# Staging the S5 output-matrix powers in dense tiles, with ScalarE spreading them into the padded layout, and reordering the lambda and q/k norm steps

A Trainium2 kernel in raw Bass, reviewed for correctness before it was run.

## The reference

~~~python
import math
import jax, jax.numpy as jnp
from jax import lax
import numpy as np
D_MODEL = 1024
BATCH = 1
SEQ = 256
DEPTH = 1
CHUNK = 64
Q_BLOCK = 128
SSM_WIDTH = D_MODEL // 2
SSM_GROUP = 16
SSM_GROUPS = SSM_WIDTH // SSM_GROUP
SSM_STATE = 64
ATT_HEADS = 4
ATT_SUB_DIM = 64
ATT_V_DIM = 2 * ATT_SUB_DIM
ATT_QK_WIDTH = ATT_HEADS * 2 * ATT_SUB_DIM
ATT_V_WIDTH = ATT_HEADS * ATT_V_DIM
IN_WIDTH = SSM_WIDTH + 2 * ATT_QK_WIDTH + ATT_V_WIDTH + 2 * D_MODEL
N_EXPERTS = 32
TOP_K = 4
D_EXPERT = D_MODEL
SWIGLU_ALPHA = 1.702
SWIGLU_LIMIT = 7.0
MOE_BLOCK = 256
RMS_EPS = 1e-6
kernel_name = "hybrid_s5_diffattn_moe_block"
def rms_norm(x, g):
    xf = x.astype(jnp.float32)
    y = xf * lax.rsqrt(jnp.mean(xf * xf, axis=-1, keepdims=True) + RMS_EPS)
    return (y * g.astype(jnp.float32)).astype(x.dtype)
def _complex_linear_combine(left, right):
    a1r, a1i, b1r, b1i = left
    a2r, a2i, b2r, b2i = right
    ar = a2r * a1r - a2i * a1i
    ai = a2r * a1i + a2i * a1r
    br = a2r * b1r - a2i * b1i + b2r
    bi = a2r * b1i + a2i * b1r + b2i
    return (ar, ai, br, bi)
def s5_branch(u, a_re, a_im, log_dt, b_re, b_im, c_re, c_im, d_skip, w_glu, b_glu):
    f32 = jnp.float32
    bsz, seq, _ = u.shape
    ug = u.astype(f32).reshape(bsz, seq, SSM_GROUPS, SSM_GROUP)
    dt = jnp.exp(log_dt.astype(f32))[:, None]
    lr = a_re.astype(f32)
    li = a_im.astype(f32)
    mag = jnp.exp(lr * dt)
    abar_r = mag * jnp.cos(li * dt)
    abar_i = mag * jnp.sin(li * dt)
    den = lr * lr + li * li
    nr = abar_r - 1.0
    ni = abar_i
    coef_r = (nr * lr + ni * li) / den
    coef_i = (ni * lr - nr * li) / den
    br_ = b_re.astype(f32)
    bi_ = b_im.astype(f32)
    bbar_r = coef_r[..., None] * br_ - coef_i[..., None] * bi_
    bbar_i = coef_r[..., None] * bi_ + coef_i[..., None] * br_
    inp_r = jnp.einsum('blgh,gph->blgp', ug, bbar_r)
    inp_i = jnp.einsum('blgh,gph->blgp', ug, bbar_i)
    a_r = jnp.broadcast_to(abar_r, inp_r.shape)
    a_i = jnp.broadcast_to(abar_i, inp_i.shape)
    _, _, st_r, st_i = lax.associative_scan(
        _complex_linear_combine, (a_r, a_i, inp_r, inp_i), axis=1)
    y = (jnp.einsum('blgp,ghp->blgh', st_r, c_re.astype(f32))
         - jnp.einsum('blgp,ghp->blgh', st_i, c_im.astype(f32))
         + d_skip.astype(f32).reshape(SSM_GROUPS, SSM_GROUP) * ug)
    y = jax.nn.gelu(y.reshape(bsz, seq, SSM_WIDTH))
    y = y * jax.nn.sigmoid(y @ w_glu.astype(f32) + b_glu.astype(f32))
    return y.astype(u.dtype)
def diff_attention(q, k, v, q_g, k_g, lq1, lk1, lq2, lk2, subln_g, lambda_init):
    f32 = jnp.float32
    bsz, seq, _ = q.shape
    q = rms_norm(q.reshape(bsz, seq, ATT_HEADS, 2, ATT_SUB_DIM), q_g)
    k = rms_norm(k.reshape(bsz, seq, ATT_HEADS, 2, ATT_SUB_DIM), k_g)
    v = v.reshape(bsz, seq, ATT_HEADS, ATT_V_DIM)
    lam = (jnp.exp(jnp.sum(lq1.astype(f32) * lk1.astype(f32)))
           - jnp.exp(jnp.sum(lq2.astype(f32) * lk2.astype(f32))) + lambda_init)
    n_blocks = seq // Q_BLOCK
    q_blocks = q.reshape(bsz, n_blocks, Q_BLOCK, ATT_HEADS, 2, ATT_SUB_DIM).transpose(1, 0, 2, 3, 4, 5)
    key_chunk = jnp.arange(seq) // CHUNK
    scale = ATT_SUB_DIM ** -0.5
    def one_block(args):
        qblk, bi = args
        qpos = bi * Q_BLOCK + jnp.arange(Q_BLOCK)
        allowed = key_chunk[None, :] <= (qpos // CHUNK)[:, None]
        s = jnp.einsum('bqhtd,bkhtd->bhtqk', qblk, k).astype(f32) * scale
        p = jax.nn.softmax(jnp.where(allowed, s, -jnp.inf), axis=-1)
        w = p[:, :, 0] - lam * p[:, :, 1]
        return jnp.einsum('bhqk,bkhe->bqhe', w.astype(v.dtype), v)
    o = lax.map(one_block, (q_blocks, jnp.arange(n_blocks)))
    o = o.transpose(1, 0, 2, 3, 4).reshape(bsz, seq, ATT_HEADS, ATT_V_DIM)
    o = rms_norm(o, subln_g) * (1.0 - lambda_init)
    return o.reshape(bsz, seq, ATT_V_WIDTH)
def moe_ffn(hn, w_router, b_router, w_up, b_up, w_down, b_down):
    bsz, seq, dm = hn.shape
    xf = hn.reshape(-1, dm)
    n_tok = xf.shape[0]
    logits = (xf @ w_router + b_router).astype(jnp.float32)
    top_v, top_i = lax.top_k(logits, TOP_K)
    top_w = jax.nn.softmax(top_v, axis=-1)
    m = n_tok * TOP_K
    flat_e = top_i.reshape(-1)
    flat_tok = jnp.repeat(jnp.arange(n_tok, dtype=jnp.int32), TOP_K)
    flat_w = top_w.reshape(-1)
    order = jnp.argsort(flat_e)
    sorted_e = flat_e[order]
    counts = jnp.bincount(flat_e, length=N_EXPERTS)
    padded = ((counts + MOE_BLOCK - 1) // MOE_BLOCK) * MOE_BLOCK
    pad_end = jnp.cumsum(padded)
    pad_start = pad_end - padded
    start = jnp.cumsum(counts) - counts
    dest = pad_start[sorted_e] + jnp.arange(m) - start[sorted_e]
    n_rows = ((m + MOE_BLOCK - 1) // MOE_BLOCK) * MOE_BLOCK + N_EXPERTS * MOE_BLOCK
    n_blocks = n_rows // MOE_BLOCK
    row_tok = jnp.zeros((n_rows,), jnp.int32).at[dest].set(flat_tok[order])
    row_w = jnp.zeros((n_rows,), jnp.float32).at[dest].set(flat_w[order])
    block_e = jnp.minimum(
        jnp.searchsorted(pad_end, jnp.arange(n_blocks) * MOE_BLOCK, side='right'), N_EXPERTS - 1)
    xs = xf[row_tok].reshape(n_blocks, MOE_BLOCK, dm)
    def expert_block(args):
        xb, e = args
        hup = xb @ w_up[e] + b_up[e]
        glu = jnp.minimum(hup[:, 0::2], SWIGLU_LIMIT)
        lin = jnp.clip(hup[:, 1::2], -SWIGLU_LIMIT, SWIGLU_LIMIT)
        act = glu * jax.nn.sigmoid(SWIGLU_ALPHA * glu) * (lin + 1.0)
        return act @ w_down[e] + b_down[e]
    ys = lax.map(expert_block, (xs, block_e)).reshape(n_rows, dm)
    out = jnp.zeros_like(xf).at[row_tok].add(ys * row_w[:, None].astype(ys.dtype))
    return out.reshape(bsz, seq, dm)
def setup_inputs(seed: int = 0) -> dict:
    key = jax.random.key(seed)
    ks = jax.random.split(key, 32)
    f32 = jnp.float32
    def nrm(k, shape, scale):
        return jax.random.normal(k, shape, f32) * scale
    G, P, H, S = SSM_GROUPS, SSM_STATE, SSM_GROUP, SSM_WIDTH
    a_im_init = jnp.pi * jnp.arange(P, dtype=f32)
    return {
        "x": nrm(ks[0], (BATCH, SEQ, D_MODEL), 1.0),
        "norm1_g": 1.0 + nrm(ks[1], (DEPTH, D_MODEL), 0.02),
        "w_in": nrm(ks[2], (DEPTH, D_MODEL, IN_WIDTH), D_MODEL ** -0.5),
        "b_gate": nrm(ks[3], (DEPTH, 2 * D_MODEL), 0.01),
        "ssm_a_re": -0.5 + nrm(ks[4], (DEPTH, G, P), 0.01),
        "ssm_a_im": a_im_init + nrm(ks[5], (DEPTH, G, P), 0.01),
        "ssm_log_dt": jax.random.uniform(ks[6], (DEPTH, G), f32, math.log(1e-3), math.log(1e-1)),
        "ssm_b_re": nrm(ks[7], (DEPTH, G, P, H), (2 * H) ** -0.5),
        "ssm_b_im": nrm(ks[8], (DEPTH, G, P, H), (2 * H) ** -0.5),
        "ssm_c_re": nrm(ks[9], (DEPTH, G, H, P), (2 * P) ** -0.5),
        "ssm_c_im": nrm(ks[10], (DEPTH, G, H, P), (2 * P) ** -0.5),
        "ssm_d": nrm(ks[11], (DEPTH, S), 1.0),
        "ssm_w_glu": nrm(ks[12], (DEPTH, S, S), S ** -0.5),
        "ssm_b_glu": nrm(ks[13], (DEPTH, S), 0.01),
        "q_norm_g": 1.0 + nrm(ks[14], (DEPTH, ATT_SUB_DIM), 0.02),
        "k_norm_g": 1.0 + nrm(ks[15], (DEPTH, ATT_SUB_DIM), 0.02),
        "lambda_q1": nrm(ks[16], (DEPTH, ATT_SUB_DIM), 0.1),
        "lambda_k1": nrm(ks[17], (DEPTH, ATT_SUB_DIM), 0.1),
        "lambda_q2": nrm(ks[18], (DEPTH, ATT_SUB_DIM), 0.1),
        "lambda_k2": nrm(ks[19], (DEPTH, ATT_SUB_DIM), 0.1),
        "subln_g": 1.0 + nrm(ks[20], (DEPTH, ATT_V_DIM), 0.02),
        "w_proj_ssm": nrm(ks[21], (DEPTH, S, D_MODEL), S ** -0.5),
        "w_proj_att": nrm(ks[22], (DEPTH, ATT_V_WIDTH, D_MODEL), ATT_V_WIDTH ** -0.5),
        "w_out": nrm(ks[23], (DEPTH, D_MODEL, D_MODEL), D_MODEL ** -0.5),
        "norm2_g": 1.0 + nrm(ks[24], (DEPTH, D_MODEL), 0.02),
        "w_router": nrm(ks[25], (DEPTH, D_MODEL, N_EXPERTS), D_MODEL ** -0.5),
        "b_router": nrm(ks[26], (DEPTH, N_EXPERTS), 0.01),
        "w_up": nrm(ks[27], (DEPTH, N_EXPERTS, D_MODEL, 2 * D_EXPERT), D_MODEL ** -0.5),
        "b_up": nrm(ks[28], (DEPTH, N_EXPERTS, 2 * D_EXPERT), 0.01),
        "w_down": nrm(ks[29], (DEPTH, N_EXPERTS, D_EXPERT, D_MODEL), D_EXPERT ** -0.5),
        "b_down": nrm(ks[30], (DEPTH, N_EXPERTS, D_MODEL), 0.01),
    }
def reference(x, norm1_g, w_in, b_gate, ssm_a_re, ssm_a_im, ssm_log_dt, ssm_b_re, ssm_b_im,
              ssm_c_re, ssm_c_im, ssm_d, ssm_w_glu, ssm_b_glu, q_norm_g, k_norm_g,
              lambda_q1, lambda_k1, lambda_q2, lambda_k2, subln_g, w_proj_ssm, w_proj_att,
              w_out, norm2_g, w_router, b_router, w_up, b_up, w_down, b_down):
    split_at = [SSM_WIDTH,
                SSM_WIDTH + ATT_QK_WIDTH,
                SSM_WIDTH + 2 * ATT_QK_WIDTH,
                SSM_WIDTH + 2 * ATT_QK_WIDTH + ATT_V_WIDTH,
                SSM_WIDTH + 2 * ATT_QK_WIDTH + ATT_V_WIDTH + D_MODEL]
    h = x
    for l in range(DEPTH):
        lambda_init = 0.8 - 0.6 * math.exp(-0.3 * l)
        xn = rms_norm(h, norm1_g[l])
        z = xn @ w_in[l]
        u, q, k, v, g_ssm, g_att = jnp.split(z, split_at, axis=-1)
        y_ssm = s5_branch(u, ssm_a_re[l], ssm_a_im[l], ssm_log_dt[l], ssm_b_re[l], ssm_b_im[l],
                          ssm_c_re[l], ssm_c_im[l], ssm_d[l], ssm_w_glu[l], ssm_b_glu[l])
        y_att = diff_attention(q, k, v, q_norm_g[l], k_norm_g[l], lambda_q1[l], lambda_k1[l],
                               lambda_q2[l], lambda_k2[l], subln_g[l], lambda_init)
        gate_ssm = jax.nn.sigmoid(g_ssm + b_gate[l, :D_MODEL])
        gate_att = jax.nn.sigmoid(g_att + b_gate[l, D_MODEL:])
        mixed = gate_ssm * (y_ssm @ w_proj_ssm[l]) + gate_att * (y_att @ w_proj_att[l])
        h = h + mixed @ w_out[l]
        hn = rms_norm(h, norm2_g[l])
        h = h + moe_ffn(hn, w_router[l], b_router[l], w_up[l], b_up[l], w_down[l], b_down[l])
    return h
_drawn_inputs = setup_inputs
def setup_inputs(seed=0):
    import zlib
    import numpy as np
    out = dict(_drawn_inputs(seed))
    spreads = {}
    factors = {'b_gate': 8.0,
     'ssm_a_re': 64.0,
     'ssm_c_re': 3.117,
     'ssm_b_glu': 23.535,
     'k_norm_g': 3.022,
     'b_up': 8.0,
     'b_down': 8.0,
     'ssm_b_re': 2.988,
     'ssm_b_im': 3.91,
     'ssm_c_im': 8.0}
    for name, (base, spread) in spreads.items():
        noise = np.random.default_rng([zlib.crc32(name.encode()), seed]).standard_normal(out[name].shape)
        drawn = base * np.exp(spread * noise) if base else spread * noise
        out[name] = __import__('jax').numpy.asarray(drawn.astype(out[name].dtype))
    for name, factor in factors.items():
        out[name] = (out[name] * factor).astype(out[name].dtype)
    return out
~~~

## The kernel before

This version passed the check below.

Parts that the change does not touch are left out, as marked.

~~~python
import math
from contextlib import ExitStack
import concourse.bass as bass
from concourse import mybir
ALU = mybir.AluOpType
ACT = mybir.ActivationFunctionType
F32 = mybir.dt.float32
I32 = mybir.dt.int32
U32 = mybir.dt.uint32
AX = mybir.AxisListType.X
P = 128
D = 1024
TOK = 256
TT = TOK // P
KT = D // P
G, PS, H = 32, 64, 16
GG = G // 2
S = G * H
L = P // H
NC = TOK // L
HEADS, SUB = 4, 64
AW = HEADS * 2 * SUB
WIN = S + 3 * AW + 2 * D
CHUNK = 64
E, TOPK = 32, 4
SLOTS = 64
EXTRA = TOK * TOPK // (SLOTS + 1)
TURN = E // 2
ALPHA, LIMIT, EPS = 1.702, 7.0, 1e-6
LAMBDA_INIT = 0.8 - 0.6 * math.exp(0.0)
BIG = 1e30
ROUND = 1.5 * 2.0 ** 23
# ... lines 33 to 35 left out
PIECE = 256
PIECES = 25
LC = 3 * E
RING = 3
SEMS = """diag scale_ps ident a_in c_in b_in vec_in d_in lam_in dve_step pool_step x_sq x_var x_rs xn xT_ps xT dt aT_in
 aT_ps cT_ps trig sincos win_t cp_ready u_sb dram_out u_back q_sq v_sb qk_var qk_rs qk_tm wT_ps wT_sb
 kk_ps kk_sb kk_d m_zero m_in cp_zero U_ps U_sb st_ps st_sb sT_ps s_prev y_ps y_sb yT_ps gelu_sq
 gelu_w gelu_s yT glu_ps glu_s yg gate_sb qkT_ps qkT kz_fill score smax prob lam_e lam_n wt w_ps
 w_sb oT_ps o_sq o_ms o_var o_rs oT ps_ssm ps_att mixed h h_sq h_var h_rs wr_g hT_ps hT lg_ps top_e
 top_x gw rk_ps gT_ps gT bd_in bsel table_in table sel xr_ps xrow xg_ps xg swt_ps swT glu_sb
 sig act aT2_ps aT2 ysb summed up_used dn_used bup_used dsel fin fin_out wr_in loop_z u_turn
 ahead_in up_tail dn_tail wg gated first_rows row_left row_right cT g1_in gate_ps out_ps rank routed o_read row_used up_half warm""".split()
def mixer_and_experts(nc, a, out):
    ctx = ExitStack()
    with ctx:
        KB = 256
        arena = ctx.enter_context(nc.sbuf_tensor("arena", [P, 207 * KB], F32))
        u_dram = nc.dram_tensor("u_scratch", (TOK, S), F32, kind="Internal").ap()
        table_dram = nc.dram_tensor("table_scratch", (P, 3), I32, kind="Internal").ap()
        def at(kb, *dims):
            n = 1
            for d in dims:
                n *= d
            o = int(kb * KB)
            v = arena[:, o:o + n]
            names = "abcd"[:len(dims)]
            if len(dims) > 1:
                v = v.rearrange(f"p ({' '.join(names)}) -> p {' '.join(names)}",
                                **{k: d for k, d in zip(names, dims)})
            return v
        UT, DT = KT // 2, KT // 4
        SHARED = UT - 2
        ORDER = (SHARED, *range(SHARED), SHARED + 1)
        ORDER_0 = (0, 2, 1, 3)
        ORDER_LAST = (*range(SHARED, UT), *range(SHARED))
        up_w = [[at(16 * j, 2, 2, D) for j in range(UT)] for _ in range(2)]
        up_w[1][SHARED:] = [at(kb, 2, 2, D) for kb in (104, 160)]
        dn_w = [[at(kb, 4, D) for kb in (64, 80)], [at(kb, 4, D) for kb in (176, 120)]]
        CW = 9 * H
        CR = at(0, GG, 2, CW)
        CI = at(18, GG, 2, CW)
        WR = at(36, GG, P)
        WI = at(44, GG, P)
        KK = at(36, 4, 2, P)
        WIN_M = at(52, GG, 2, P)
        MM = at(68, G, P)
        tA = at(68, GG, 9, H)
        tB = at(172, GG, 9, H)
        U = at(84, 8, 4, NC)
        uc = at(88, L, P)
        uc2 = at(92, 8, L, H)
        Y_sb = at(88, L, 4, 2, H)
        wg = at(68, 4, 4, P)
        u_tm = at(92, TT, S)
        S_sb = at(92, 4, 2, P)
        hx = at(96, TT, D)
        Rr, Ri = at(104, GG, NC), at(106, GG, NC)
        magz = at(108, GG, NC)
        bbr, bbi = at(110, GG, H), at(111, GG, H)
        oT = at(104, HEADS, TOK)
        o2 = at(108, HEADS, TOK)
        xnT = at(112, KT, TOK)
        xT = at(84, KT, TOK)
        diag = at(194, TT, P)
        x_scale = at(195, TOK)
        stream = [at(120 + 8 * i, 8, PIECE) for i in range(RING)]
        last_piece = at(112, 8, PIECE)
        gates = at(144, 16, TOK)
        x_junk = at(144, TT, D)
        c_sb = at(152, 2, 4, 2, PS)
        br_raw, bi_raw = at(156, GG, H), at(157, GG, H)
        q_tm, k_tm = at(160, TT, AW), at(164, TT, AW)
        yg = at(160, 4, TOK)
        ge1, ge2 = at(160, L, 4, NC), at(164, L, 4, NC)
        o_rs = at(164, HEADS, TOK)
        v_tm = at(168, TT, AW)
        qz = at(172, 2, HEADS, TOK)
        kz = at(180, 2, HEADS, TOK)
        mixT = at(144, KT, TOK)
        mtmp = at(176, 2, 2 * TOK)
        prob = at(188, 2, 2 * TOK)
        wmix = at(192, 2, TOK)
        wTs = at(194, 2, 2, P)
        cTr, cTi = at(188, GG, H), at(189, GG, H)
        Pr, Pi = at(190, GG, 9), at(190.75, GG, 9)
        Vr, Vi = at(191.5, GG, L), at(192, GG, L)
        scratch = [at(184 + i, GG, H) for i in range(4)]
        scratch_2 = [at(192 + i, GG, H) for i in range(4)]
# ... lines 124 to 136 left out
        def sm(o, *dims):
# ... lines 138 to 142 left out
            if len(dims) > 1:
                v = v.rearrange(f"p ({' '.join(names)}) -> p {' '.join(names)}",
                                **{k: d for k, d in zip(names, dims)})
            return v
        g1 = sm(0, KT)
        bgate = sm(8, 16)
# ... lines 149 to 152 left out
        iop = sm(32, 1)
        lamv = sm(33, 8)
        subg = sm(41, 1)
        qg = sm(42, 1)
# ... lines 157 to 160 left out
        mg = sm(208, 2, GG)
        qv = sm(240, 2, TT, 8)
        smx = sm(272, 2, 2)
        nmx = sm(276, 2, 2)
# ... lines 165 to 175 left out
        natA = at(158, 4, P)
        lamrow = at(198, 4, SUB)
        hT = at(152, KT, P)
        def part(tile, n):
            return tile.rearrange("p (r n j) -> p n r j", r=4, n=2)[:, n]
        ahead_row = [at(152, 512), at(154, 512), at(144, 512), at(158, 512)]
        bup = at(156, 512)
# ... lines 183 to 219 left out
        B = [ctx.enter_context(nc.psum_tensor(f"bank{i}", [P, 512], F32)) for i in range(8)]
        s = {n: ctx.enter_context(nc.semaphore(n)) for n in SEMS}
        x_in = [ctx.enter_context(nc.semaphore(f"x{t}_in")) for t in range(TT)]
        last_in = ctx.enter_context(nc.semaphore("last_piece_in"))
        slot_in = [ctx.enter_context(nc.semaphore(f"slot{i}_in")) for i in range(RING)]
        up_in = [[ctx.enter_context(nc.semaphore(f"up{i}_in")) for i in range(UT)]] * 2
        up_in[1] = up_in[0][:SHARED] + [ctx.enter_context(nc.semaphore(f"up{i}_in_odd")) for i in range(SHARED, UT)]
        dn_in = [[ctx.enter_context(nc.semaphore(f"dn{i}_in_{parity}")) for i in range(DT)]
                 for parity in ("even", "odd")]
        piece_used = ctx.enter_context(nc.semaphore("piece_used"))
        bup_in = ctx.enter_context(nc.semaphore("bup_in"))
        def slot_of(i):
            return last_piece if i == PIECES - 1 else stream[i % RING]
        def halves(i):
            return slot_of(i).rearrange("p a b -> p (a b)").rearrange("p (k n) -> p k n", k=4)
        def piece(i):
            slot = slot_of(i)
            if i < 8:
                w = a["w_in"][0].rearrange("(k p) n -> p k n", p=P)
                return [(halves(i), w[:, 4 * (i % 2):4 * (i % 2) + 4, 512 * (i // 2):512 * (i // 2) + 512])]
            if i < 16:
                w = a["w_in"][0].rearrange("(k p) n -> p k n", p=P)
                return [(slot, w[:, :, i * PIECE:(i + 1) * PIECE])]
            if i == 16:
                v = slot.rearrange("p a b -> p (a b)").rearrange("p (q n) -> p q n", q=4)
                w = a["ssm_w_glu"][0]
                return [(v[32 * t:32 * t + 32], w[P * t:P * t + P].rearrange("(q r) n -> r q n", q=4))
                        for t in range(4)]
            if i < 19:
                v = slot.rearrange("p a b -> p (a b)").rearrange("p (q n) -> p q n", q=4)
                w = a["w_proj_ssm"][0][:, (i - 17) * 512:(i - 16) * 512]
                return [(v[32 * t:32 * t + 32], w[P * t:P * t + P].rearrange("(q r) n -> r q n", q=4))
                        for t in range(4)]
            if i < 21:
                v = slot.rearrange("p a b -> p (a b)").rearrange("p (q n) -> p q n", q=4)
                w = a["w_proj_att"][0].rearrange("(k p) n -> p k n", p=P)
                return [(v, w[:, :, (i - 19) * 512:(i - 18) * 512])]
            w = a["w_out"][0].rearrange("(k p) n -> p k n", p=P)
            c = i - 21
            return [(halves(i), w[:, 4 * (c % 2):4 * (c % 2) + 4, 512 * (c // 2):512 * (c // 2) + 512])]
        def pv(i):
            return stream[i % RING].rearrange("p a b -> p (a b)").rearrange("p (q n) -> p q n", q=4)
# ... lines 262 to 267 left out
        def _(sp):
# ... lines 269 to 278 left out
            for dst, src in piece(0):
                sp.dma_start(dst, src).then_inc(slot_in[0], 16)
            for src, o in ((a["ssm_a_re"], 0), (a["ssm_a_im"], 1)):
                sp.dma_start(natA[0:GG, o, :], src[0].rearrange("(g t) p -> g (t p)", t=2))\
# ... lines 283 to 287 left out
            for i in (*range(21), PIECES - 1, *range(21, PIECES - 1)):
# ... lines 289 to 301 left out
                if i > 0:
                    for dst, src in piece(i):
                        sp.dma_start(dst, src).then_inc(arrived, 16)
                else:
                    for n, half in enumerate((a["ssm_c_re"], a["ssm_c_im"])):
# ... lines 307 to 310 left out
                if i == 3:
                    for n, name in enumerate(("lambda_q1", "lambda_k1", "lambda_q2", "lambda_k2")):
                        sp.dma_start(lamrow[:, n, :], a[name][0:1, :].to_broadcast([P, SUB]))\
                          .then_inc(s["lam_in"], 16)
                if i == 4:
                    skip = a["ssm_d"][0:1, :].rearrange("o (i q n) -> o q i n", i=4, q=4)
# ... lines 317 to 341 left out
                for j in downs_after.get(i, ()):
                    load_dn(0, 0, 0, j)
            def load_row(dst, e, r):
                return sp.dma_start(dst, w_up[e, 0:2 * P, :].rearrange("(p r) (h n) -> r p h n", r=2, h=2)[r])
            def load_ahead_part(q):
# ... lines 347 to 438 left out
        def _(pool):
# ... lines 440 to 473 left out
            pool.memset(CR[64:P, :, 0, :], 0.0)
            pool.memset(CI[64:P, :, 0, :], 0.0).then_inc(s["cp_zero"], 1)
            pool.wait_ge(s["cp_zero"], 1)
            pool.wait_ge(s["xT"], 4)
            pool.wait_ge(s["x_rs"], 3)
# ... lines 479 to 521 left out
        def _(pe):
# ... lines 523 to 837 left out
            def turn_first(j):
                pe.wait_ge(s["row_right"] if j else s["row_left"], 1)
                transposes([(B[2 + j][:, P * r:P * r + P], xrow[:, P * (2 * j + r):P * (2 * j + r) + P])
                            for r in range(2)]).then_inc(s["xg_ps"], 1)
            def dense():
                pe.matmul(B[5][:, 0:256], ident, hx[:, 0, 0:256], start=True, stop=True, skip_group_check=True)
            gather_first(0, (0,))
# ... lines 845 to 848 left out
            ranks(1)
            dense()
            def gather(nth):
                pe.wait_ge(s["sel"], nth + 1)
# ... lines 853 to 862 left out
            def scatter(tokens=range(TT), turned=swT, last=False):
                for t in tokens:
                    for n in range(2):
                        r = slice(64 * n, 64 * n + 64)
                        product = pe.matmul(B[4 + 2 * t + n][:, :], turned[r, t, :], y_s[r, :], start=False,
                                            stop=last, skip_group_check=True)
# ... lines 869 to 877 left out
            def weighted_biases():
                pe.wait_ge(s["gT"], 1)
                pe.wait_ge(s["bd_in"], 32)
                for t in range(TT):
                    for n in range(2):
                        rows = slice(E * n, E * n + E)
                        pe.matmul(B[4 + 2 * t + n][:, :], gwT[rows, P * t:P * t + P], bdn[rows, :],
                                  start=True, stop=False, skip_group_check=True)
# ... lines 886 to 970 left out
            expert_block(2, 0)
            with pe.Fori(3, last_b - 2, 2) as b:
                expert_block(b, 1)
                expert_block(b + 1, 0)
            expert_block(last_b - 2, 1)
            expert_block(last_b - 1, 0, next_to_last=True)
            expert_block(last_b, 1, last_block=True)
            pe.wait_ge(s["ysb"], fourth_last + 4)
            scatter(turned=swT_last, last=True)
        @block.scalar
        def _(act):
            act.dma_start(g1, a["norm1_g"][0].rearrange("(k p) -> p k", p=P),
                          allow_slow_non_contiguous=True).then_inc(s["g1_in"], 16)
            act.wait_ge(s["warm"], 1)
            act.activation(warm, warm, ACT.Sqrt)
            for t in range(TT):
                act.wait_ge(x_in[t], 16)
                act.activation(x_junk[:, t, :], hx[:, t, :], ACT.Square, accum_out=xs[:, t:t + 1])\
                    .then_inc(s["x_sq"], 1)
                act.wait_ge(s["x_var"], t + 1)
                act.activation(xr[:, t:t + 1], xs[:, t:t + 1], ACT.Sqrt).then_inc(s["x_rs"], 1)
            act.wait_ge(s["a_in"], 48)
            act.activation(dts[0:GG], dts[0:GG], ACT.Exp).then_inc(s["dt"], 1)
            b_raw = [(dst, src[0].rearrange("(g t) p h -> (t p) g h", t=2))
                     for dst, src in ((br_raw, a["ssm_b_re"]), (bi_raw, a["ssm_b_im"]))]
            act.dma_start(b_raw[0][0], b_raw[0][1]).then_inc(s["b_in"], 16)
            act.wait_ge(s["scale_ps"], 1)
            act.activation(x_scale, B[7][:, 0:TOK], ACT.Copy).then_inc(s["x_rs"], 1)
            act.wait_ge(s["trig"], 1)
            act.activation(mg[:, 0, :], pa[:, 2, :], ACT.Exp)
            act.activation(mg[:, 1, :], pa[:, 2, :], ACT.Exp, scale=float(L))
            act.activation(tr[:, 3, :], tr[:, 2, :], ACT.Sin)
            act.activation(tr[:, 4, :], tr[:, 1, :], ACT.Sin).then_inc(s["sincos"], 1)
            act.dma_start(b_raw[1][0], b_raw[1][1]).then_inc(s["b_in"], 16)
            for t in range(TT):
                act.wait_ge(piece_used, 2)
                act.activation(u_tm[:, t, :], B[t][:, :], ACT.Copy, scale=xr[:, t:t + 1]).then_inc(s["u_sb"], 1)
            act.wait_ge(s["lam_e"], 1)
            act.activation(lamv[:, 0:2], lamv[:, 2:4], ACT.Exp).then_inc(s["lam_n"], 1)
            for n, dst in enumerate((q_tm, k_tm)):
                act.wait_ge(piece_used, 4 + 2 * n)
                for t in range(TT):
                    act.activation(dst[:, t, :], B[2 + 2 * n + t][:, :], ACT.Square)\
                        .then_inc(s["q_sq"], 1)
            act.wait_ge(piece_used, 8)
            for t in range(TT):
                act.activation(v_tm[:, t, :], B[6 + t][:, :], ACT.Copy).then_inc(s["v_sb"], 1)
            act.wait_ge(s["qk_var"], 1)
            act.activation(qv, qv, ACT.Sqrt).then_inc(s["qk_rs"], 1)
            act.wait_ge(s["vec_in"], 16 * 10)
            def gate(n):
                if n % 2 == 0:
                    act.wait_ge(s["gate_ps"], n // 2 + 1)
                else:
                    act.wait_ge(piece_used, 9 + n // 2)
                act.activation(gates[:, n, :], B[n % 2][:, 0:TOK],
                               ACT.Sigmoid, bias=bgate[:, n:n + 1]).then_inc(s["gate_sb"], 1)
            for n in range(2):
                gate(n)
            for f in range(8):
                act.wait_ge(s["wT_ps"], f + 1)
                act.activation(WIN_M[:, 2 * f:2 * f + 2].rearrange("p a b c -> p (a b c)"),
                               B[4 + f % 4][:, :], ACT.Copy).then_inc(s["wT_sb"], 1)
            act.wait_ge(s["u_back"], 64)
            act.activation(uc2.rearrange("p r s h -> p s r h"), uc.rearrange("p s (r h) -> p s r h", h=H),
                           ACT.Copy).then_inc(s["u_turn"], 1)
            for f in range(2):
                act.wait_ge(s["kk_ps"], f + 1)
                act.activation(KK[:, 2 * f:2 * f + 2].rearrange("p a b c -> p (a b c)"),
                               B[4 + f][:, :], ACT.Copy).then_inc(s["kk_sb"], 1)
            for m in range(2):
                act.wait_ge(s["U_ps"], m + 1)
                act.activation(U[:, 4 * m:4 * m + 4].rearrange("p a b c -> p (a b c)"),
                               B[6 + m][:, :], ACT.Copy).then_inc(s["U_sb"], 1)
            for m in range(2):
                act.wait_ge(s["st_ps"], m + 1)
                act.activation(S_sb[:, 2 * m:2 * m + 2].rearrange("p a b c -> p (a b c)"),
                               B[6 + m][:, :], ACT.Copy).then_inc(s["st_sb"], 1)
            for n in (2, 3, 4):
                gate(n)
            def chunk_outputs():
                for m in range(2):
                    act.wait_ge(s["y_ps"], m + 1)
                    for i in range(2):
                        act.activation(Y_sb[:, :, 2 * m + i].rearrange("p t g h -> p g t h"),
                                       B[6 + m][:, 256 * i:256 * i + 256]
                                       .rearrange("p (g t h) -> p g t h", g=2, h=H),
                                       ACT.Copy).then_inc(s["y_sb"], 1)
            def gelu_squares():
                for m in range(2):
# ... lines 1061 to 1073 left out
            def turned(u):
# ... lines 1075 to 1078 left out
                act.activation(wTs[:, u % 2, 0:t + 1, :].rearrange("p a b -> p (a b)"),
                               B[2 + u % 2][:, 0:P * (t + 1)], ACT.Copy).then_inc(s["w_sb"], 1)
            def turned_w_glu():
                act.wait_ge(s["y_ps"], 2)
                act.wait_ge(slot_in[16 % RING], 16 * sum(len(piece(j)) for j in range(16 % RING, 17, RING)))
                for q in range(4):
                    last = act.activation(wg[:, q].rearrange("p c (t r) -> p c t r", t=4),
                                          pv(16)[:, q, :].rearrange("p (t c r) -> p c t r", t=4, c=4), ACT.Copy)
                last.then_inc(s["wg"], 1)
            def gelu_sigmoid():
# ... lines 1089 to 1126 left out
            act.wait_ge(s["o_var"], 1)
            act.activation(o_rs, o_rs, ACT.Sqrt).then_inc(s["o_rs"], 1)
            def h_square(t, half):
                act.wait_ge(s["h"], 2 * t + half + 1)
# ... lines 1131 to 1134 left out
            def h_turned(t, half):
# ... lines 1136 to 1138 left out
                act.activation(hT[:, 4 * half:4 * half + 4, :],
                               B[4 + half][:, :].rearrange("p (k n) -> p k n", k=4),
                               ACT.Copy).then_inc(s["hT"], 1)
            def h_scale(t):
                act.wait_ge(s["h_var"], t + 1)
                act.activation(hrs[:, t:t + 1], hv[:, t:t + 1], ACT.Sqrt).then_inc(s["h_rs"], 1)
            h_square(0, 0)
            h_square(0, 1)
# ... lines 1147 to 1150 left out
            h_turned(1, 0)
            for quarter, total in enumerate((xs2[:, 1, 1:2], xs_right)):
                act.wait_ge(s["h"], 4 + quarter)
                act.wait_ge(s["h_sq"], 3 + quarter)
# ... lines 1155 to 1157 left out
                act.activation(hT[:, 4 + 2 * quarter:6 + 2 * quarter, :],
                               B[1 if quarter else 5][:, 0:256].rearrange("p (k n) -> p k n", k=2),
                               ACT.Copy).then_inc(s["hT"], 1)
            h_scale(1)
            act.wait_ge(s["first_rows"], 1)
            act.activation(xrow.rearrange("q (j r p) -> q j r p", j=2, r=2)[:, 0],
                           B[2][:, 0:256].rearrange("q (p r) -> q r p", r=2), ACT.Copy).then_inc(s["row_left"], 1)
            act.wait_ge(s["top_e"], 1)
            for t in range(TT):
                act.activation(top_w[:, t, 0:TOPK], top_v[:, t, 0:TOPK], ACT.Exp,
                               bias=xs[:, t:t + 1], accum_out=xr[:, t:t + 1]).then_inc(s["top_x"], 1)
            def gathered_rows(nth):
                act.wait_ge(s["xr_ps"], nth - 1)
                act.activation(xrow.rearrange("q (j r p) -> q j r p", j=2, r=2),
                               B[2][:, :].rearrange("q (j p r) -> q j r p", j=2, r=2), ACT.Copy).then_inc(s["xrow"], 1)
            def selection_turned(b, home):
                act.wait_ge(s["swt_ps"], b + 1)
                act.activation(home.rearrange("p a b -> p (a b)"), B[3][:, 0:2 * P], ACT.Copy).then_inc(s["swT"], 1)
            def expert_block(b, last_block=False):
                if last_block:
# ... lines 1178 to 1184 left out
                act.wait_ge(s["aT2_ps"], b + 1)
                act.activation((actT_last if last_block else actT).rearrange("p a b c -> p (a b c)"), B[3][:, :], ACT.Copy)\
                    .then_inc(s["aT2"], 1)
                act.wait_ge(s["dn_used"], DT * b + DT)
                act.activation(y_s, B[3][:, :], ACT.Copy).then_inc(s["ysb"], 1)
            act.wait_ge(s["loop_z"], 1)
            expert_block(0)
# ... lines 1192 to 1198 left out
        def _(dve):
            steps = [0]
            def link(ins):
                steps[0] += 1
                ins.then_inc(s["dve_step"], 1)
                dve.wait_ge(s["dve_step"], steps[0])
            TTo, TS, STT = dve.tensor_tensor, dve.tensor_scalar, dve.scalar_tensor_tensor
            def turned(t, half):
                dve.wait_ge(s["xT_ps"], 2 * t + half + 1)
# ... lines 1208 to 1233 left out
            link(TS(kk, pa[:, 3, :], 1 / (2 * math.pi), ROUND, ALU.mult, ALU.add))
            link(TS(kk, kk, ROUND, None, ALU.subtract))
            link(STT(r, kk, -TWO_PI_1, pa[:, 3, :], ALU.mult, ALU.add))
            link(STT(r, kk, -TWO_PI_2, r, ALU.mult, ALU.add))
            link(STT(r, kk, -TWO_PI_3, r, ALU.mult, ALU.add))
            link(TS(r, r, 3.1415925, -3.1415925, ALU.min, ALU.max))
            link(TS(rc, r, -1.0, None, ALU.mult))
            link(TTo(rc, rc, r, ALU.max))
            TS(rc, rc, -1.0, math.pi / 2, ALU.mult, ALU.add).then_inc(s["trig"], 1)
            for ri, dst in enumerate((cTr, cTi)):
                dve.wait_ge(s["cT_ps"], ri + 1)
                v = B[5 + ri][:, :].rearrange("p (g t h) -> p g t h", t=2, h=H)
                for t in range(2):
                    last = dve.tensor_copy(dst[64 * t:64 * t + 64], v[64 * t:64 * t + 64, :, t, :])
            last.then_inc(s["cT"], 1)
            dve.wait_ge(s["cT"], 1)
            def cmul(outr, outi, ar, ai, br, bi, shape, room=scratch):
# ... lines 1251 to 1255 left out
                    v = v.rearrange("p a b -> p (a b)")[:, 0:n]
                    t.append(v if len(shape) == 1 else v.rearrange("p (a b) -> p a b", a=shape[0]))
                TTo(t[0], ar, br, ALU.mult)
                TTo(t[1], ai, bi, ALU.mult)
                TTo(t[2], ar, bi, ALU.mult)
                link(TTo(t[3], ai, br, ALU.mult))
                TTo(outr, t[0], t[1], ALU.subtract)
                link(TTo(outi, t[2], t[3], ALU.add))
            def per_pair(v, n):
                return v.unsqueeze(2).to_broadcast([P, GG, n])
            dve.wait_ge(s["sincos"], 1)
            dve.memset(Pr[:, :, 0], 1.0)
            dve.memset(Pi[:, :, 0], 0.0)
            TTo(Pr[:, :, 1], mg[:, 0, :], cs, ALU.mult)
            link(TTo(Pi[:, :, 1], mg[:, 0, :], sn, ALU.mult))
            for n in (1, 2, 4):
                cmul(Pr[:, :, n + 1:2 * n + 1], Pi[:, :, n + 1:2 * n + 1], Pr[:, :, 1:n + 1], Pi[:, :, 1:n + 1],
                     per_pair(Pr[:, :, n], n), per_pair(Pi[:, :, n], n), (GG, n))
            for t in range(L):
                dve.tensor_copy(Vr[:, :, t], Pr[:, :, L - 1 - t])
                last = dve.tensor_copy(Vi[:, :, t], Pi[:, :, L - 1 - t])
            link(last)
            lr, li = pa[:, 0, :], pa[:, 1, :]
            t0, t1, t2, t3, t4, t5 = t16
            TTo(t0, lr, lr, ALU.mult)
            TTo(t1, li, li, ALU.mult)
            link(TS(t2, Pr[:, :, 1], 1.0, None, ALU.subtract))
            link(TTo(t0, t0, t1, ALU.add))
            TTo(t1, t2, lr, ALU.mult)
            TTo(t3, Pi[:, :, 1], li, ALU.mult)
            TTo(t4, Pi[:, :, 1], lr, ALU.mult)
            link(TTo(t5, t2, li, ALU.mult))
            dve.reciprocal(t0, t0)
            TTo(t1, t1, t3, ALU.add)
            link(TTo(t4, t4, t5, ALU.subtract))
            TTo(cfr, t1, t0, ALU.mult)
            link(TTo(cfi, t4, t0, ALU.mult))
            dve.wait_ge(s["b_in"], 32)
            cmul(bbr, bbi, br_raw, bi_raw, per_pair(cfr, H), per_pair(cfi, H), (GG, H))
            dve.wait_ge(s["cp_zero"], 1)
            def four(v, n, e):
                return v.unsqueeze(2).to_broadcast([P, GG, n, H]) if e else \
                    v.unsqueeze(3).to_broadcast([P, GG, n, H])
            CRv, CIv = [v.rearrange("p g t (e h) -> p g t e h", h=H) for v in (CR, CI)]
            TTo(tA, four(Pr, 9, 0), four(cTr, 9, 1), ALU.mult)
            link(TTo(tB, four(Pi, 9, 0), four(cTi, 9, 1), ALU.mult))
            for t in range(2):
                o = slice(64 * t, 64 * t + 64)
                last = TTo(CRv[o, :, t], tA[o], tB[o], ALU.subtract)
            link(last)
            TTo(tA, four(Pr, 9, 0), four(cTi, 9, 1), ALU.mult)
            link(TTo(tB, four(Pi, 9, 0), four(cTr, 9, 1), ALU.mult))
            for t in range(2):
                o = slice(64 * t, 64 * t + 64)
                last = STT(CIv[o, :, t], tA[o], -1.0, tB[o], ALU.mult, ALU.subtract)
            last.then_inc(s["cp_ready"], 1)
            dve.wait_ge(s["cp_ready"], 1)
            WRv, WIv = [v.rearrange("p g (e h) -> p g e h", h=H) for v in (WR, WI)]
            tAw, tBw = tA[:, :, 0:L], tB[:, :, 0:L]
            TTo(tAw, four(Vr, L, 0), four(bbr, L, 1), ALU.mult)
            link(TTo(tBw, four(Vi, L, 0), four(bbi, L, 1), ALU.mult))
            link(TTo(WRv, tAw, tBw, ALU.subtract))
            TTo(tAw, four(Vr, L, 0), four(bbi, L, 1), ALU.mult)
            link(TTo(tBw, four(Vi, L, 0), four(bbr, L, 1), ALU.mult))
            TTo(WIv, tAw, tBw, ALU.add).then_inc(s["win_t"], 1)
            dve.wait_ge(s["lam_in"], 64)
            for i in range(2):
                last = dve.tensor_tensor_reduce(lamrow[:, 2 * i, :], lamrow[:, 2 * i, :],
                                                lamrow[:, 2 * i + 1, :], 1.0, 0.0, ALU.mult, ALU.add,
                                                lamv[:, 2 + i:3 + i])
            last.then_inc(s["lam_e"], 1)
            dve.wait_ge(s["q_sq"], 4)
            for n, src in enumerate((q_tm, k_tm)):
                last = dve.tensor_reduce(qv[:, n].rearrange("p t g -> p (t g)"),
                                         src.rearrange("p t (g d) -> p (t g) d", d=SUB), AX, ALU.add)
            link(last)
            link(TS(qv, qv, 1.0 / SUB, EPS, ALU.mult, ALU.add))
            dve.reciprocal(qv, qv).then_inc(s["qk_var"], 1)
            dve.wait_ge(s["qk_rs"], 1)
            for n, dst in enumerate((q_tm, k_tm)):
                for t in range(TT):
                    TTo(dst[:, t, :].rearrange("p (g d) -> p g d", d=SUB),
                        B[2 + 2 * n + t][:, :].rearrange("p (g d) -> p g d", d=SUB),
                        qv[:, n, t, :].unsqueeze(2).to_broadcast([P, 8, SUB]), ALU.mult)\
                        .then_inc(s["qk_tm"], 1)
            dve.wait_ge(s["lam_n"], 1)
            link(TTo(lamv[:, 4:5], lamv[:, 1:2], lamv[:, 0:1], ALU.subtract))
            link(TS(lamv[:, 4:5], lamv[:, 4:5], LAMBDA_INIT, None, ALU.subtract))
            link(dve.tensor_copy(e8r, cs))
            link(dve.tensor_copy(e8i, sn))
            for _ in range(3):
                cmul(t16[0], t16[1], e8r, e8i, e8r, e8i, (GG,), scratch_2)
                dve.tensor_copy(e8r, t16[0])
                link(dve.tensor_copy(e8i, t16[1]))
            dve.memset(Rr[:, :, 0], 1.0)
            dve.memset(Ri[:, :, 0], 0.0)
            dve.tensor_copy(Rr[:, :, 1], e8r)
            link(dve.tensor_copy(Ri[:, :, 1], e8i))
            for n in (1, 2, 4, 8, 15):
                cmul(Rr[:, :, n + 1:2 * n + 1], Ri[:, :, n + 1:2 * n + 1], Rr[:, :, 1:n + 1], Ri[:, :, 1:n + 1],
                     per_pair(Rr[:, :, n], n), per_pair(Ri[:, :, n], n), (GG, n), scratch_2)
            cmul(Rr[:, :, 31:32], Ri[:, :, 31:32], Rr[:, :, 30:31], Ri[:, :, 30:31],
                 Rr[:, :, 1:2], Ri[:, :, 1:2], (GG, 1), scratch_2)
            dve.tensor_copy(magz, per_pair(mg[:, 1, :], NC))
            dve.wait_ge(s["ident"], 1)
            link(dve.tensor_reduce(hsel, ident.rearrange("p (k h) -> p h k", h=H), AX, ALU.add))
            dve.tensor_reduce(e_rows, ident.rearrange("p (k e) -> p e k", e=E), AX, ALU.add)
            link(dve.memset(magz[:, :, 0], 0.0))
            dve.wait_ge(s["d_in"], 64)
            link(TTo(dd.rearrange("p i t h -> p (i t) h"), dB.rearrange("p i t h -> p (i t) h"),
# ... lines 1366 to 1370 left out
            dve.wait_ge(s["vec_in"], 16 * 10)
            for n, (dst, gain) in enumerate(((qz, qg), (kz, kg))):
                for t in range(TT):
                    dve.wait_ge(s["qkT_ps"], 2 * n + t + 1)
                    for sub in range(2):
                        o = slice(64 * sub, 64 * sub + 64)
                        last = TS(dst[o, sub, :, P * t:P * t + P],
                                  B[2 + t][o, :].rearrange("p (h q) -> p h q", h=HEADS),
                                  gain[o], None, ALU.mult)
# ... lines 1380 to 1388 left out
            TTo(i0, i0, i1, ALU.add)
            link(TTo(i2, i2, i3, ALU.subtract))
            flat = lambda v: v.rearrange("p g c -> p (g c)")
            dve.tensor_tensor_scan(flat(i1), flat(magz), flat(i0), 0.0, ALU.mult, ALU.add)
            link(dve.tensor_tensor_scan(flat(i3), flat(magz), flat(i2), 0.0, ALU.mult, ALU.add))
            dve.memset(Spr[:, :, 0], 0.0)
            dve.memset(Spi[:, :, 0], 0.0)
            w = slice(0, NC - 1)
            TTo(i0[:, :, w], i1[:, :, w], Rr[:, :, w], ALU.mult)
            link(TTo(i2[:, :, w], i3[:, :, w], Ri[:, :, w], ALU.mult))
            link(TTo(Spr[:, :, 1:], i0[:, :, w], i2[:, :, w], ALU.subtract))
            TTo(i0[:, :, w], i3[:, :, w], Rr[:, :, w], ALU.mult)
            link(TTo(i2[:, :, w], i1[:, :, w], Ri[:, :, w], ALU.mult))
# ... lines 1402 to 1412 left out
            def difference(u):
                t = u % 2
                dve.wait_ge(s["prob"], 2 * u + 2)
                link(dve.reciprocal(rinv[:, u % 2, :], rsum[:, u % 2, :]))
                link(TTo(rinv[:, u % 2, 1:2], rinv[:, u % 2, 1:2], lamv[:, 4:5], ALU.mult))
                if u >= 2:
                    dve.wait_ge(s["w_ps"], u - 1)
                wu = wmix[:, u % 2, 0:P * (t + 1)]
                link(TS(wu, probs(u, 1), rinv[:, u % 2, 1:2], None, ALU.mult))
                STT(wu, probs(u, 0), rinv[:, u % 2, 0:1], wu, ALU.mult, ALU.add).then_inc(s["wt"], 1)
            for h in range(HEADS):
                row_max(2 * h)
# ... lines 1425 to 1427 left out
            for m in range(2):
                dve.wait_ge(s["gelu_sq"], m + 1)
                o = slice(4 * m, 4 * m + 4)
                y = B[6 + m][:, :].rearrange("p (t q c) -> p t q c", t=4, q=4)
                link(TS(ge1[:, o], ge1[:, o], 0.044715, 1.0, ALU.mult, ALU.add))
# ... lines 1433 to 1449 left out
            dve.reciprocal(o_rs, o_rs).then_inc(s["o_var"], 1)
            link(TS(lamv[:, 5:6], subg, 1.0 - LAMBDA_INIT, None, ALU.mult))
            dve.wait_ge(s["o_rs"], 1)
            for m in range(2):
                last = STT(oT[:, 2 * m:2 * m + 2, :].rearrange("p a b -> p (a b)"), B[4 + m][:, :],
                           lamv[:, 5:6], o_rs[:, 2 * m:2 * m + 2, :].rearrange("p a b -> p (a b)"),
                           ALU.mult, ALU.mult)
            last.then_inc(s["oT"], 1)
# ... lines 1458 to 1525 left out
            TS(xs, top_v[:, :, 0], -1.0, None, ALU.mult).then_inc(s["top_e"], 1)
            def one_hot(dst, e, first, weighted):
                copies = 2 if weighted else 1
                for t in range(TT):
# ... lines 1530 to 1637 left out
_INS = ["x", "norm1_g", "w_in", "b_gate", "ssm_a_re", "ssm_a_im", "ssm_log_dt", "ssm_b_re", "ssm_b_im",
# ... lines 1639 to 1641 left out
def kernel(**inputs):
# ... lines 1643 to 1647 left out
    for name in _INS:
        v = np.ascontiguousarray(inputs[name])
        arrays[f"in_{name}"] = v
        aps[name] = nc.dram_tensor(f"in_{name}", v.shape, mybir.dt.from_np(v.dtype), kind="ExternalInput").ap()
    out = nc.dram_tensor("out_y", (1, TOK, D), F32, kind="ExternalOutput").ap()
# ... lines 1653 to 1656 left out
~~~

## The change

The change takes the half-partition writes of `CR` and `CI` off VectorE. VectorE now computes each product once over all 128 partitions into the dense tiles `c_re` and `c_im`, and ScalarE copies the two partition halves into the zero-padded layout. The lambda reductions move ahead of this work so that ScalarE gets `lam_e` early, and the q/k square root moves ahead of the `v` copies so that VectorE can normalise q and k sooner. `tA` moves from 68 to 75 KiB.

~~~diff
--- before.py
+++ after.py
@@ -78,10 +78,11 @@
         WI = at(44, GG, P)
         KK = at(36, 4, 2, P)
         WIN_M = at(52, GG, 2, P)
         MM = at(68, G, P)
-        tA = at(68, GG, 9, H)
+        tA = at(75, GG, 9, H)
         tB = at(172, GG, 9, H)
+        c_re, c_im = at(52, GG, 9, H), at(144, GG, 9, H)
         U = at(84, 8, 4, NC)
         uc = at(88, L, P)
         uc2 = at(92, 8, L, H)
         Y_sb = at(88, L, 4, 2, H)
@@ -1006,18 +1007,29 @@
                 act.wait_ge(piece_used, 2)
                 act.activation(u_tm[:, t, :], B[t][:, :], ACT.Copy, scale=xr[:, t:t + 1]).then_inc(s["u_sb"], 1)
             act.wait_ge(s["lam_e"], 1)
             act.activation(lamv[:, 0:2], lamv[:, 2:4], ACT.Exp).then_inc(s["lam_n"], 1)
-            for n, dst in enumerate((q_tm, k_tm)):
+            def spread(n, dense, padded):
+                act.wait_ge(s["cp_ready"], n + 1)
+                act.wait_ge(s["cp_zero"], 1)
+                for t in range(2):
+                    o = slice(64 * t, 64 * t + 64)
+                    last = act.activation(padded[o, :, t, :], dense[o].rearrange("p g e h -> p g (e h)"), ACT.Copy)
+                return last
+            def norm_squares(n, dst):
                 act.wait_ge(piece_used, 4 + 2 * n)
                 for t in range(TT):
                     act.activation(dst[:, t, :], B[2 + 2 * n + t][:, :], ACT.Square)\
                         .then_inc(s["q_sq"], 1)
+            spread(0, c_re, CR)
+            norm_squares(0, q_tm)
+            spread(1, c_im, CI).then_inc(s["cp_ready"], 1)
+            norm_squares(1, k_tm)
+            act.wait_ge(s["qk_var"], 1)
+            act.activation(qv, qv, ACT.Sqrt).then_inc(s["qk_rs"], 1)
             act.wait_ge(piece_used, 8)
             for t in range(TT):
                 act.activation(v_tm[:, t, :], B[6 + t][:, :], ACT.Copy).then_inc(s["v_sb"], 1)
-            act.wait_ge(s["qk_var"], 1)
-            act.activation(qv, qv, ACT.Sqrt).then_inc(s["qk_rs"], 1)
             act.wait_ge(s["vec_in"], 16 * 10)
             def gate(n):
                 if n % 2 == 0:
                     act.wait_ge(s["gate_ps"], n // 2 + 1)
@@ -1291,40 +1303,32 @@
             TTo(cfr, t1, t0, ALU.mult)
             link(TTo(cfi, t4, t0, ALU.mult))
             dve.wait_ge(s["b_in"], 32)
             cmul(bbr, bbi, br_raw, bi_raw, per_pair(cfr, H), per_pair(cfi, H), (GG, H))
-            dve.wait_ge(s["cp_zero"], 1)
+            dve.wait_ge(s["lam_in"], 64)
+            for i in range(2):
+                last = dve.tensor_tensor_reduce(lamrow[:, 2 * i, :], lamrow[:, 2 * i, :],
+                                                lamrow[:, 2 * i + 1, :], 1.0, 0.0, ALU.mult, ALU.add,
+                                                lamv[:, 2 + i:3 + i])
+            last.then_inc(s["lam_e"], 1)
             def four(v, n, e):
                 return v.unsqueeze(2).to_broadcast([P, GG, n, H]) if e else \
                     v.unsqueeze(3).to_broadcast([P, GG, n, H])
-            CRv, CIv = [v.rearrange("p g t (e h) -> p g t e h", h=H) for v in (CR, CI)]
             TTo(tA, four(Pr, 9, 0), four(cTr, 9, 1), ALU.mult)
             link(TTo(tB, four(Pi, 9, 0), four(cTi, 9, 1), ALU.mult))
-            for t in range(2):
-                o = slice(64 * t, 64 * t + 64)
-                last = TTo(CRv[o, :, t], tA[o], tB[o], ALU.subtract)
-            link(last)
+            TTo(c_re, tA, tB, ALU.subtract).then_inc(s["cp_ready"], 1)
             TTo(tA, four(Pr, 9, 0), four(cTi, 9, 1), ALU.mult)
             link(TTo(tB, four(Pi, 9, 0), four(cTr, 9, 1), ALU.mult))
-            for t in range(2):
-                o = slice(64 * t, 64 * t + 64)
-                last = STT(CIv[o, :, t], tA[o], -1.0, tB[o], ALU.mult, ALU.subtract)
-            last.then_inc(s["cp_ready"], 1)
-            dve.wait_ge(s["cp_ready"], 1)
+            STT(c_im, tA, -1.0, tB, ALU.mult, ALU.subtract).then_inc(s["cp_ready"], 1)
+            dve.wait_ge(s["cp_ready"], 2)
             WRv, WIv = [v.rearrange("p g (e h) -> p g e h", h=H) for v in (WR, WI)]
             tAw, tBw = tA[:, :, 0:L], tB[:, :, 0:L]
             TTo(tAw, four(Vr, L, 0), four(bbr, L, 1), ALU.mult)
             link(TTo(tBw, four(Vi, L, 0), four(bbi, L, 1), ALU.mult))
             link(TTo(WRv, tAw, tBw, ALU.subtract))
             TTo(tAw, four(Vr, L, 0), four(bbi, L, 1), ALU.mult)
             link(TTo(tBw, four(Vi, L, 0), four(bbr, L, 1), ALU.mult))
             TTo(WIv, tAw, tBw, ALU.add).then_inc(s["win_t"], 1)
-            dve.wait_ge(s["lam_in"], 64)
-            for i in range(2):
-                last = dve.tensor_tensor_reduce(lamrow[:, 2 * i, :], lamrow[:, 2 * i, :],
-                                                lamrow[:, 2 * i + 1, :], 1.0, 0.0, ALU.mult, ALU.add,
-                                                lamv[:, 2 + i:3 + i])
-            last.then_inc(s["lam_e"], 1)
             dve.wait_ge(s["q_sq"], 4)
             for n, src in enumerate((q_tm, k_tm)):
                 last = dve.tensor_reduce(qv[:, n].rearrange("p t g -> p (t g)"),
                                          src.rearrange("p t (g d) -> p (t g) d", d=SUB), AX, ALU.add)
~~~

## The check

The check is the build for the chip, then a run in the instruction-level simulator with its race detector on. The run must end, and the outputs must be finite and agree with the reference within bounds. The ways it can end:

A. it passes
B. a data race: two accesses to the same memory (SBUF, PSUM or DRAM) that nothing orders, a PSUM bank conflict among them
C. a semaphore race: a wait that different increments can meet, or an increment or clear that is not ordered with a wait and can change what the wait sees
D. deadlock or hang: instructions wait on each other for ever, whether the build finds the cycle, the simulator stops, or the run times out
E. NaN or inf turns up in an output or on the way
F. wrong values: finite, but they differ from the reference by more than the check allows
G. a read of memory that was never written or still holds another tile's data, or an access out of bounds
H. the build refuses the kernel: no space, an operand or instruction that the hardware rules do not allow, or a check of the builder such as low-precision accumulation
I. the chip stops the program with an error

## The review, before the run

**VectorE reuse of `tA` and `tB` (least trusted).** The old code ended the real part with `link(last)`, so VectorE waited for both `CRv` writes before it rewrote `tA`. The new code issues `TTo(c_re, tA, tB, ALU.subtract).then_inc(s["cp_ready"], 1)`, and the next instruction is `TTo(tA, four(Pr, 9, 0), four(cTi, 9, 1), ALU.mult)`. `tB` is rewritten straight after.

The increment is there, but VectorE does not wait for it. Its next wait is the `link` on the second `tB` product, which comes after both overwrites. Each instruction covers 16·9·16 = 2304 elements per partition, so the reader may still be in flight when the writer is issued.

Everywhere else this file puts a wait at such a reuse: `link(TTo(WRv, tAw, tBw, ALU.subtract))` before `tAw` is rewritten, `link(TTo(Spr[:, :, 1:], ...))` before `i0`, and `link(TTo(t0, t0, t1, ALU.add))` before `t1`. The imaginary half keeps its own with `dve.wait_ge(s["cp_ready"], 2)`.

The Trainium skill's VectorE page says that the drain between VectorE operations does not make a same-engine read-after-write safe. It does not measure this write-after-read direction. In-order streaming would probably give right values, but no semaphore orders the pair.

**`cp_ready` counts.** VectorE raises it to 1 and then 2. ScalarE waits for 1 and 2, then raises it to 3 after `spread(1, c_im, CI)`. The third increment follows a wait for 2, so the increments are totally ordered. VectorE's wait for 2 is met by its own second one.

**TensorE readers of `CR` and `CI`.** The TensorE code is unchanged, so a hidden wait for 1 would now be too early by itself. The KK products land in B[4] and B[5], which ScalarE must first empty of the WIN transposes (`wT_sb` at least 5 and 6). Those copies follow both spreads on ScalarE, so bank reuse orders the reads.

**`c_re`, 52..61 KiB.** It lies inside `WIN_M` (52..68). ScalarE is the later writer. Its `qk_var` wait depends on its own `q_sq`, issued after the spreads, so the spreads are complete by then.

**`c_im`, 144..153 KiB.** It overlaps `x_junk` (144..152), whose writes are finished before `sincos`, for which VectorE waits. It overlaps `c_sb` at 152..153, whose transposes are finished at `cT_ps` 2, also waited for. The gates overwrite it only after `qk_var`.

**`tA`, now 75..84 KiB.** It stays inside `MM` (68..84) and ends where `xT` begins. The clearing of `MM` is not shown. It had to wait for the last use of `tA` before, but a split clear could now conflict.

**Removed `cp_zero` wait on VectorE.** VectorE no longer writes `CR` or `CI`. ScalarE waits for `cp_zero` before it does, and it writes the other half-blocks.

**Deadlock.** `lam_in` is loaded at stream piece 3, which needs only early pieces consumed. `cp_ready` needs `sincos`, `b_in` and the C transposes, all earlier. `qk_var` needs `q_sq` 4, which ScalarE issues before waiting. Nothing visible on that path needs `v_sb`, so the `v` copies can safely move later.

**Earlier `lam_e`.** ScalarE no longer learns from it that the W products are finished. Among its next writes, `q_tm` and `k_tm` (160..168) are clear of `tB` (172..181).

**Shapes and numerics.** `dense[o]` flattens to [64, 16, 144], matching `padded[o, :, t, :]`. The signs are unchanged: `tA - tB` and `-tA - tB`. Both halves are written, and Pool zeroes the rest.

**PSUM.** ScalarE reads B[6] and B[7] for `v` while VectorE reads B[2] to B[5], so the banks differ.

Every other suspicion closes, apart from the unseen Pool lines. The missing wait between the `c_re` read and the `tA` rewrite does not.

Chances: A 37%, B 50%, C 3%, D 3%, E 1%, F 2%, G 2%, H 1%, I 1%.

Forecast: B

## The result

The version failed with a data race.

~~~text
RaceCondition: Single-core race (core 0)
WRITE(arena) without proper synchronization with prior op READ(arena) which is DVE instruction #90, but this WRITE is only synchronized with DVE instructions through #89.
Prior Instruction I-2813 : DVE TensorTensor wait:S[dve_step]>=27 out=[dt.float32@arena_set+13312:[[52992, 128], [1, 2304]]] in=[dt.float32@arena_set+19200:[[52992, 128], [1, 2304]], dt.float32@arena_set+44032:[[52992, 128], [1, 2304]]] op=AluOpType.subtract  update:S[cp_ready]++1
Current Instruction I-2814 : DVE TensorTensor out=[dt.float32@arena_set+19200:[[52992, 128], [1, 2304]]] in=[dt.float32@arena_set+48640:[[52992, 128], [1, 144], [0, 16]], dt.float32@arena_set+48384:[[52992, 128], [16, 16], [0, 9], [1, 16]]] op=AluOpType.mult 
~~~

## The repair

A later version passed the same check. Against the failing version:

~~~diff
--- before.py
+++ after.py
@@ -1007,28 +1007,27 @@
                 act.wait_ge(piece_used, 2)
                 act.activation(u_tm[:, t, :], B[t][:, :], ACT.Copy, scale=xr[:, t:t + 1]).then_inc(s["u_sb"], 1)
             act.wait_ge(s["lam_e"], 1)
             act.activation(lamv[:, 0:2], lamv[:, 2:4], ACT.Exp).then_inc(s["lam_n"], 1)
             def spread(n, dense, padded):
                 act.wait_ge(s["cp_ready"], n + 1)
                 act.wait_ge(s["cp_zero"], 1)
                 for t in range(2):
                     o = slice(64 * t, 64 * t + 64)
-                    last = act.activation(padded[o, :, t, :], dense[o].rearrange("p g e h -> p g (e h)"), ACT.Copy)
-                return last
+                    act.activation(padded[o, :, t, :], dense[o].rearrange("p g e h -> p g (e h)"), ACT.Copy)
             def norm_squares(n, dst):
                 act.wait_ge(piece_used, 4 + 2 * n)
                 for t in range(TT):
                     act.activation(dst[:, t, :], B[2 + 2 * n + t][:, :], ACT.Square)\
                         .then_inc(s["q_sq"], 1)
             spread(0, c_re, CR)
             norm_squares(0, q_tm)
-            spread(1, c_im, CI).then_inc(s["cp_ready"], 1)
+            spread(1, c_im, CI)
             norm_squares(1, k_tm)
             act.wait_ge(s["qk_var"], 1)
             act.activation(qv, qv, ACT.Sqrt).then_inc(s["qk_rs"], 1)
             act.wait_ge(piece_used, 8)
             for t in range(TT):
                 act.activation(v_tm[:, t, :], B[6 + t][:, :], ACT.Copy).then_inc(s["v_sb"], 1)
             act.wait_ge(s["vec_in"], 16 * 10)
             def gate(n):
                 if n % 2 == 0:
@@ -1310,18 +1309,19 @@
                                                 lamrow[:, 2 * i + 1, :], 1.0, 0.0, ALU.mult, ALU.add,
                                                 lamv[:, 2 + i:3 + i])
             last.then_inc(s["lam_e"], 1)
             def four(v, n, e):
                 return v.unsqueeze(2).to_broadcast([P, GG, n, H]) if e else \
                     v.unsqueeze(3).to_broadcast([P, GG, n, H])
             TTo(tA, four(Pr, 9, 0), four(cTr, 9, 1), ALU.mult)
             link(TTo(tB, four(Pi, 9, 0), four(cTi, 9, 1), ALU.mult))
             TTo(c_re, tA, tB, ALU.subtract).then_inc(s["cp_ready"], 1)
+            dve.wait_ge(s["cp_ready"], 1)
             TTo(tA, four(Pr, 9, 0), four(cTi, 9, 1), ALU.mult)
             link(TTo(tB, four(Pi, 9, 0), four(cTr, 9, 1), ALU.mult))
             STT(c_im, tA, -1.0, tB, ALU.mult, ALU.subtract).then_inc(s["cp_ready"], 1)
             dve.wait_ge(s["cp_ready"], 2)
             WRv, WIv = [v.rearrange("p g (e h) -> p g e h", h=H) for v in (WR, WI)]
             tAw, tBw = tA[:, :, 0:L], tB[:, :, 0:L]
             TTo(tAw, four(Vr, L, 0), four(bbr, L, 1), ALU.mult)
             link(TTo(tBw, four(Vi, L, 0), four(bbi, L, 1), ALU.mult))
             link(TTo(WRv, tAw, tBw, ALU.subtract))
~~~

## Which parts matter

Each of these was run through the same check:

- only the part of the repair at lines 1025 to 1025 (from `spread(1, c_im, CI).then_inc(s["cp_ready"], 1)`) of the failing version: failed with a data race, as before
- only the part of the repair at lines 1319 to 1319 (from `TTo(tA, four(Pr, 9, 0), four(cTi, 9, 1), ALU.mult)`) of the failing version: passed the check

## Why

The fault is one missing wait on VectorE between two neighbouring instructions in the output-matrix block:

`TTo(c_re, tA, tB, ALU.subtract).then_inc(s["cp_ready"], 1)`
`TTo(tA, four(Pr, 9, 0), four(cTi, 9, 1), ALU.mult)`

The first reads `tA` and `tB`; the second overwrites `tA`. Before the change, the real part ended with `link(last)`, which raised `dve_step` and waited for it. The change moved the increment to `cp_ready`, which ScalarE needs for `spread`, and the VectorE wait that came with `link` disappeared.

The addresses in the message identify the pair. The arena counts 256 floats per KiB.
- 13312 is 52·256, which is `c_re`.
- 19200 is 75·256, which is `tA`.
- 44032 is 172·256, which is `tB`.
- 48640 is 190·256, which is `Pr`, and 48384 is 189·256, which is `cTr, cTi = at(188, GG, H), at(189, GG, H)`, so `cTi`.

I-2813 is therefore the subtraction into `c_re`, and I-2814 is the product of `Pr` and `cTi` into `tA`. Each covers 2304 elements per partition, all of `tA`.

I-2813 is VectorE instruction #90. It carries `wait:S[dve_step]>=27`, the wait left by the `link` on the preceding `tB` product. That orders everything through #89. I-2814 is printed with no wait at all, so nothing covers #90. `update:S[cp_ready]++1` on I-2813 announces its completion, but VectorE does not look at it before the overwrite. The following product rewrites `tB`, which #90 also reads, with no wait in between either. The checker stopped before it.

The line that removes the fault is `dve.wait_ge(s["cp_ready"], 1)`, inserted before the rewrite of `tA`. Run alone, it passed. It is a real ordering: the increment belongs to the subtraction, and the only one that can bring the count to 1 is that one, since VectorE's second increment comes later in its own program and ScalarE's follows its own wait for 2. The wait covers the rewrites of both `tA` and `tB`. The imaginary half already had `dve.wait_ge(s["cp_ready"], 2)` before `tAw` and `tBw` are written.

Dropping `.then_inc(s["cp_ready"], 1)` from `spread(1, c_im, CI)` has nothing to do with the fault. Alone, it failed with the same race, and the wait alone passed with that third increment still present. The removal of `last` and `return last` in `spread` goes with that clean-up and was not run by itself.

The run of the wait alone also clears the rest of the change for this check: the moved `tA`, the places of `c_re` and `c_im`, the earlier lambda reductions and the later `v` copies.

What stays open is whether the failing version would have computed right values, because the check stopped at the race. A `link` in place of the `cp_ready` increment would not serve, since it raises `dve_step` where ScalarE waits on `cp_ready`.

## On a chip

Nothing shown settles whether a chip would go wrong here. The Trainium skill's VectorE page says that the drain between VectorE instructions is not a data-visibility fence, but its stale cases are reads after writes, and this is a write after a read. Both instructions walk `tA` in the same order on an in-order engine, so the overwrite probably trails the reads, which is an inference and not a measurement.

## The review in hindsight

The review named the fault and the letter. The deciding step was to compare the removed `link(last)` with what replaced it: "The increment is there, but VectorE does not wait for it." It then found the next VectorE wait and placed it after both overwrites.

It was right as well that the third `cp_ready` increment was harmless, since the run with the wait alone kept it and passed. The suspicions it left open about the lines not printed, such as the clearing of `MM` against the moved `tA`, also turned out harmless in that run.

One small flaw lies in the weight. Letter A kept 37%; the review gives no ground for that figure, though it wrote that "In-order streaming would probably give right values". The check runs with its race detector on, so likely values could not excuse a pair that no semaphore orders. The printed code already treated same-engine reuse as needing a wait.

## What to carry to other kernels

When a helper that both increments and waits is replaced by a bare increment for another engine, look for what the lost wait was protecting on the issuing engine. Check the next writer of every operand that the instruction reads, not only the readers of its result. Program order on VectorE did not satisfy the race detector for a write after a read; a wait on the reader's own completion increment, placed before the first overwrite, did.
